# Rework of the Strassen–Winograd projection routine's product order and PSUM evacuation, with a new split of weight-staging slots and matching SBUF savings

A Trainium2 kernel in Tile, reviewed for correctness before it was run.

## The reference

~~~python
import math
import jax, jax.numpy as jnp
from jax import lax
import numpy as np
D_MODEL = 2048
BATCH = 1
SEQ = 512
DEPTH = 2
N_META = 16
CHUNK = 128
SUB = 16
EPS = 1e-6
RET_HEADS = 8
RET_DK = 128
RET_DV = 256
RET_QK = RET_HEADS * RET_DK
RET_W = RET_HEADS * RET_DV
ROPE_BASE = 10000.0
S5_W = 1024
S5_GH = 16
S5_G = S5_W // S5_GH
S5_P = 64
DT_MIN = 1e-3
DT_MAX = 1e-1
GLA_HEADS = 4
GLA_DK = 256
GLA_DV = 512
GLA_QK = GLA_HEADS * GLA_DK
GLA_W = GLA_HEADS * GLA_DV
GLA_RANK = 16
GLA_TAU = 16.0
IN_AB = 2 * RET_QK + 2 * RET_W + 2 * S5_W
OUT_AB = RET_W + S5_W
IN_C = 2 * GLA_QK + 2 * GLA_W + GLA_RANK
N_EVEN = (DEPTH + 1) // 2
N_ODD = DEPTH // 2
kernel_name = "hybrid_retention_s5_gla_meta"
def _rmsnorm(x, w):
    xf = x.astype(jnp.float32)
    y = xf * lax.rsqrt(jnp.mean(xf * xf, axis=-1, keepdims=True) + EPS)
    return (y * w.astype(jnp.float32)).astype(x.dtype)
def _head_rmsnorm(o, w):
    y = o * lax.rsqrt(jnp.mean(o * o, axis=-1, keepdims=True) + EPS)
    b, l, hh, d = o.shape
    return y.reshape(b, l, hh * d) * w.astype(jnp.float32)
def _rope(t, cos, sin):
    half = t.shape[-1] // 2
    t1, t2 = t[..., :half], t[..., half:]
    c, s = cos[None, :, None, :], sin[None, :, None, :]
    return jnp.concatenate([t1 * c - t2 * s, t1 * s + t2 * c], axis=-1)
def _to_chunks(t):
    t = jnp.pad(t, ((0, 0), (CHUNK - N_META, 0), (0, 0), (0, 0)))
    b, lp, hh, d = t.shape
    return t.reshape(b, lp // CHUNK, CHUNK, hh, d).transpose(0, 3, 1, 2, 4)
def _from_chunks(t):
    b, hh, n, c, d = t.shape
    return t.transpose(0, 2, 3, 1, 4).reshape(b, n * c, hh, d)[:, CHUNK - N_META:]
def _retention(q, k, v):
    qc, kc, vc = _to_chunks(q), _to_chunks(k), _to_chunks(v)
    bsz = qc.shape[0]
    log_g = jnp.log1p(-jnp.exp2(-5.0 - jnp.arange(RET_HEADS, dtype=jnp.float32)))
    idx = jnp.arange(CHUNK, dtype=jnp.float32)
    diff = idx[:, None] - idx[None, :]
    causal = diff >= 0
    decay = jnp.where(causal, jnp.exp(log_g[:, None, None] * jnp.maximum(diff, 0.0)), 0.0)
    scores = jnp.einsum('bhnid,bhnjd->bhnij', qc, kc) * decay[None, :, None]
    o_intra = jnp.einsum('bhnij,bhnjv->bhniv', scores, vc)
    k_w = kc * jnp.exp(log_g[:, None] * (CHUNK - 1 - idx))[None, :, None, :, None]
    kv = jnp.einsum('bhnjd,bhnjv->nbhdv', k_w, vc)
    g_chunk = jnp.exp(log_g * CHUNK)[None, :, None, None]
    def step(s, kv_n):
        return s * g_chunk + kv_n, s
    s0 = jnp.zeros((bsz, RET_HEADS, RET_DK, RET_DV), jnp.float32)
    _, s_prev = lax.scan(step, s0, kv)
    q_w = qc * jnp.exp(log_g[:, None] * (idx + 1.0))[None, :, None, :, None]
    o_inter = jnp.einsum('bhnid,nbhdv->bhniv', q_w, s_prev)
    return _from_chunks(o_intra + o_inter)
def _s5(u, lam_re, lam_im, log_dt, b_re, b_im, c_re, c_im, d, w_glu):
    bsz, L, _ = u.shape
    lam_re = lam_re.astype(jnp.float32); lam_im = lam_im.astype(jnp.float32)
    dt = jnp.exp(log_dt.astype(jnp.float32))[:, None]
    mag = jnp.exp(lam_re * dt)
    ab_re, ab_im = mag * jnp.cos(lam_im * dt), mag * jnp.sin(lam_im * dt)
    den = lam_re * lam_re + lam_im * lam_im
    nr, ni = ab_re - 1.0, ab_im
    f_re = (nr * lam_re + ni * lam_im) / den
    f_im = (ni * lam_re - nr * lam_im) / den
    b_re = b_re.astype(jnp.float32); b_im = b_im.astype(jnp.float32)
    bb_re = f_re[..., None] * b_re - f_im[..., None] * b_im
    bb_im = f_re[..., None] * b_im + f_im[..., None] * b_re
    ug = u.reshape(bsz, L, S5_G, S5_GH)
    bu_re = jnp.einsum('blgh,gph->lbgp', ug, bb_re)
    bu_im = jnp.einsum('blgh,gph->lbgp', ug, bb_im)
    a_re = jnp.broadcast_to(ab_re, bu_re.shape)
    a_im = jnp.broadcast_to(ab_im, bu_im.shape)
    def combine(e1, e2):
        a1r, a1i, b1r, b1i = e1
        a2r, a2i, b2r, b2i = e2
        return (a2r * a1r - a2i * a1i,
                a2r * a1i + a2i * a1r,
                a2r * b1r - a2i * b1i + b2r,
                a2r * b1i + a2i * b1r + b2i)
    _, _, x_re, x_im = lax.associative_scan(combine, (a_re, a_im, bu_re, bu_im), axis=0)
    y = (jnp.einsum('lbgp,ghp->blgh', x_re, c_re.astype(jnp.float32))
         - jnp.einsum('lbgp,ghp->blgh', x_im, c_im.astype(jnp.float32)))
    y = y.reshape(bsz, L, S5_W) + d.astype(jnp.float32) * u
    y = jax.nn.gelu(y)
    return y * jax.nn.sigmoid(y @ w_glu.astype(jnp.float32))
def _gla(q, k, v, log_a):
    qc, kc, vc, gc = _to_chunks(q), _to_chunks(k), _to_chunks(v), _to_chunks(log_a)
    bsz, hh, n, c, dk = qc.shape
    dv = vc.shape[-1]
    nsub = CHUNK // SUB
    b = jnp.cumsum(gc, axis=3)
    b_last = b[:, :, :, -1]
    kv = jnp.einsum('bhnjd,bhnjv->nbhdv', kc * jnp.exp(b_last[:, :, :, None] - b), vc)
    dec = jnp.exp(b_last).transpose(2, 0, 1, 3)
    def step(s, inp):
        kv_n, dec_n = inp
        return s * dec_n[..., None] + kv_n, s
    s0 = jnp.zeros((bsz, hh, dk, dv), jnp.float32)
    _, s_prev = lax.scan(step, s0, (kv, dec))
    o_inter = jnp.einsum('bhnid,nbhdv->bhniv', qc * jnp.exp(b), s_prev)
    bs = b.reshape(bsz, hh, n, nsub, SUB, dk)
    qs = qc.reshape(bsz, hh, n, nsub, SUB, dk)
    ks = kc.reshape(bsz, hh, n, nsub, SUB, dk)
    vs = vc.reshape(bsz, hh, n, nsub, SUB, dv)
    b_ref = jnp.concatenate([jnp.zeros_like(bs[:, :, :, :1, 0]), bs[:, :, :, :-1, -1]], axis=3)
    q_hat = qs * jnp.exp(bs - b_ref[:, :, :, :, None])
    j_pos = jnp.arange(CHUNK)
    before = j_pos[None, :] < (jnp.arange(nsub) * SUB)[:, None]
    expo = jnp.where(before[:, :, None], b_ref[:, :, :, :, None] - b[:, :, :, None], -jnp.inf)
    k_hat = kc[:, :, :, None] * jnp.exp(expo)
    s_cross = jnp.einsum('bhnsid,bhnsjd->bhnsij', q_hat, k_hat)
    o_cross = jnp.einsum('bhnsij,bhnjv->bhnsiv', s_cross, vc)
    tri = jnp.arange(SUB)[:, None] >= jnp.arange(SUB)[None, :]
    expo_d = jnp.where(tri[:, :, None], bs[:, :, :, :, :, None] - bs[:, :, :, :, None], -jnp.inf)
    s_diag = jnp.einsum('bhnsid,bhnsjd,bhnsijd->bhnsij', qs, ks, jnp.exp(expo_d))
    o_diag = jnp.einsum('bhnsij,bhnsjv->bhnsiv', s_diag, vs)
    o_intra = (o_cross + o_diag).reshape(bsz, hh, n, c, dv)
    return _from_chunks(o_intra + o_inter)
def _mixer_ab(h, w_in, ret_norm_w, lam_re, lam_im, log_dt, b_re, b_im, c_re, c_im, d, w_glu, w_out, cos, sin):
    bsz, L, _ = h.shape
    proj = (h @ w_in).astype(jnp.float32)
    q, k, v, z_a, u, z_b = jnp.split(
        proj, [RET_QK, 2 * RET_QK, 2 * RET_QK + RET_W, 2 * RET_QK + 2 * RET_W,
               2 * RET_QK + 2 * RET_W + S5_W], axis=-1)
    q = _rope(q.reshape(bsz, L, RET_HEADS, RET_DK), cos, sin)
    k = _rope(k.reshape(bsz, L, RET_HEADS, RET_DK), cos, sin) * (RET_DK ** -0.5)
    v = v.reshape(bsz, L, RET_HEADS, RET_DV)
    o_a = _head_rmsnorm(_retention(q, k, v), ret_norm_w) * jax.nn.silu(z_a)
    o_b = _s5(u, lam_re, lam_im, log_dt, b_re, b_im, c_re, c_im, d, w_glu) * jax.nn.silu(z_b)
    return jnp.concatenate([o_a, o_b], axis=-1).astype(h.dtype) @ w_out
def _mixer_c(h, w_in, w_gate, b_gate, norm_w, w_out):
    bsz, L, _ = h.shape
    proj = (h @ w_in).astype(jnp.float32)
    q, k, v, z, g_low = jnp.split(
        proj, [GLA_QK, 2 * GLA_QK, 2 * GLA_QK + GLA_W, 2 * GLA_QK + 2 * GLA_W], axis=-1)
    log_a = jax.nn.log_sigmoid(g_low @ w_gate.astype(jnp.float32) + b_gate.astype(jnp.float32)) / GLA_TAU
    o = _gla(q.reshape(bsz, L, GLA_HEADS, GLA_DK) * (GLA_DK ** -0.5),
             k.reshape(bsz, L, GLA_HEADS, GLA_DK),
             v.reshape(bsz, L, GLA_HEADS, GLA_DV),
             log_a.reshape(bsz, L, GLA_HEADS, GLA_DK))
    o = _head_rmsnorm(o, norm_w) * jax.nn.silu(z)
    return o.astype(h.dtype) @ w_out
def setup_inputs(seed: int = 0) -> dict:
    key = jax.random.key(seed)
    ks = jax.random.split(key, 24)
    f32 = jnp.float32
    def nrm(k, shape, scale):
        return jax.random.normal(k, shape, f32) * scale
    return {
        "x": nrm(ks[0], (BATCH, SEQ, D_MODEL), 1.0),
        "meta": nrm(ks[1], (N_META, D_MODEL), 1.0),
        "norm_ab_w": 1.0 + nrm(ks[2], (N_EVEN, D_MODEL), 0.02),
        "w_in_ab": nrm(ks[3], (N_EVEN, D_MODEL, IN_AB), D_MODEL ** -0.5),
        "ret_norm_w": 1.0 + nrm(ks[4], (N_EVEN, RET_W), 0.02),
        "s5_lam_re": -0.5 + nrm(ks[5], (N_EVEN, S5_G, S5_P), 0.01),
        "s5_lam_im": math.pi * jnp.arange(S5_P, dtype=f32) + nrm(ks[6], (N_EVEN, S5_G, S5_P), 0.01),
        "s5_log_dt": jax.random.uniform(ks[7], (N_EVEN, S5_G), f32, math.log(DT_MIN), math.log(DT_MAX)),
        "s5_b_re": nrm(ks[8], (N_EVEN, S5_G, S5_P, S5_GH), (2 * S5_GH) ** -0.5),
        "s5_b_im": nrm(ks[9], (N_EVEN, S5_G, S5_P, S5_GH), (2 * S5_GH) ** -0.5),
        "s5_c_re": nrm(ks[10], (N_EVEN, S5_G, S5_GH, S5_P), S5_P ** -0.5),
        "s5_c_im": nrm(ks[11], (N_EVEN, S5_G, S5_GH, S5_P), S5_P ** -0.5),
        "s5_d": nrm(ks[12], (N_EVEN, S5_W), 1.0),
        "s5_w_glu": nrm(ks[13], (N_EVEN, S5_W, S5_W), S5_W ** -0.5),
        "w_out_ab": nrm(ks[14], (N_EVEN, OUT_AB, D_MODEL), OUT_AB ** -0.5),
        "norm_c_w": 1.0 + nrm(ks[15], (N_ODD, D_MODEL), 0.02),
        "w_in_c": nrm(ks[16], (N_ODD, D_MODEL, IN_C), D_MODEL ** -0.5),
        "gla_w_gate": nrm(ks[17], (N_ODD, GLA_RANK, GLA_QK), GLA_RANK ** -0.5),
        "gla_b_gate": nrm(ks[18], (N_ODD, GLA_QK), 0.1),
        "gla_norm_w": 1.0 + nrm(ks[19], (N_ODD, GLA_W), 0.02),
        "w_out_c": nrm(ks[20], (N_ODD, GLA_W, D_MODEL), GLA_W ** -0.5),
        "final_norm_w": 1.0 + nrm(ks[21], (D_MODEL,), 0.02),
    }
def reference(x, meta, norm_ab_w, w_in_ab, ret_norm_w, s5_lam_re, s5_lam_im, s5_log_dt,
              s5_b_re, s5_b_im, s5_c_re, s5_c_im, s5_d, s5_w_glu, w_out_ab,
              norm_c_w, w_in_c, gla_w_gate, gla_b_gate, gla_norm_w, w_out_c, final_norm_w):
    bsz = x.shape[0]
    h = jnp.concatenate(
        [jnp.broadcast_to(meta.astype(x.dtype)[None], (bsz, N_META, D_MODEL)), x], axis=1)
    L = h.shape[1]
    pos = jnp.arange(L, dtype=jnp.float32)
    inv_freq = jnp.power(ROPE_BASE, -jnp.arange(0, RET_DK, 2, dtype=jnp.float32) / RET_DK)
    ang = pos[:, None] * inv_freq[None, :]
    cos, sin = jnp.cos(ang), jnp.sin(ang)
    for layer in range(DEPTH):
        i = layer // 2
        if layer % 2 == 0:
            h = h + _mixer_ab(_rmsnorm(h, norm_ab_w[i]), w_in_ab[i], ret_norm_w[i],
                              s5_lam_re[i], s5_lam_im[i], s5_log_dt[i], s5_b_re[i], s5_b_im[i],
                              s5_c_re[i], s5_c_im[i], s5_d[i], s5_w_glu[i], w_out_ab[i], cos, sin)
        else:
            h = h + _mixer_c(_rmsnorm(h, norm_c_w[i]), w_in_c[i], gla_w_gate[i], gla_b_gate[i],
                             gla_norm_w[i], w_out_c[i])
    return _rmsnorm(h, final_norm_w)[:, N_META:]
_drawn_inputs = setup_inputs
def setup_inputs(seed=0):
    import zlib
    import numpy as np
    out = dict(_drawn_inputs(seed))
    spreads = {}
    factors = {'ret_norm_w': 5.05,
     's5_lam_re': 64.0,
     's5_lam_im': 38.4,
     's5_log_dt': 38.736,
     's5_b_re': 54.208,
     's5_b_im': 53.624,
     's5_c_re': 54.256,
     's5_c_im': 54.384,
     'norm_c_w': 2.833,
     'gla_b_gate': 2.754,
     'gla_norm_w': 18.443,
     'final_norm_w': 7.649}
    for name, (base, spread) in spreads.items():
        noise = np.random.default_rng([zlib.crc32(name.encode()), seed]).standard_normal(out[name].shape)
        drawn = base * np.exp(spread * noise) if base else spread * noise
        out[name] = __import__('jax').numpy.asarray(drawn.astype(out[name].dtype))
    for name, factor in factors.items():
        out[name] = (out[name] * factor).astype(out[name].dtype)
    return out
~~~

## The kernel before

This version deadlocked:

~~~text
DeadlockException: Deadlock detected!
Tile wr_430 (needed by I-431, InstDMACopy from kernel.py::165) is waiting for a slot of tag 'wr' (without tag= or offset=, a tile's tag is its name) of pool 'wk' (bufs=3); all of that tag's slots are held by wr_424, wr_426, wr_428.
Tile wr_988 (needed by I-989, InstDMACopy from kernel.py::165) is waiting for a slot of tag 'wr' (without tag= or offset=, a tile's tag is its name) of pool 'wpl' (bufs=3); all of that tag's slots are held by wr_651, wr_653, wr_986.
If the tiles on a line above must be live at the same time, raise bufs= for their tag or give some of them another tag.
  line 1330, in kernel: with tile.TileContext(nc) as tc:
~~~

Parts that the change does not touch are left out, as marked.

~~~python
import math
from contextlib import ExitStack
import numpy as np
import concourse.bass as bass
import concourse.tile as tile
from concourse import mybir
from concourse._compat import with_exitstack
F32 = mybir.dt.float32
F32R = mybir.dt.float32r
I32 = mybir.dt.int32
AF = mybir.ActivationFunctionType
ALU = mybir.AluOpType
AX = mybir.AxisListType
PSUM = bass.MemoryType.PSUM
DRAM = bass.MemoryType.DRAM
P = 128
D = 2048
KT = D // P
META = 16
SEQ = 512
L = META + SEQ
HALF = L // 2
NCH = SEQ // P
EPS = 1e-6
RH, RDK, RDV = 8, 128, 256
GH, GDK, GDV = 4, 256, 512
NG, GC, NP = 64, 16, 64
T = 8
NC8 = L // T
NPAIR = NG // 2
C_Q, C_K, C_V, C_ZA, C_U, C_ZB = 0, 1024, 2048, 4096, 6144, 7168
D_Q, D_K, D_V, D_Z, D_G = 0, 1024, 2048, 4096, 6144
GR = 16
MAGIC = 12582912.0
def host_tables():
# ... lines 36 to 55 left out
    for sz in (64, 32, 16, 8, 4, 2, 1):
        col = []
        for b in range(P // (2 * sz)):
            for u in range(sz):
                m = (i // (2 * sz) == b) & (i % (2 * sz) < sz)
                col.append(m)
        levels.append(np.stack(col, 1))
    cst1 = np.concatenate(levels + [np.eye(P)], 1)
    cst = np.concatenate([ident, hmask], 1)
    return {k: np.ascontiguousarray(v.astype(f)) for k, v in dict(cst=cst, cst0=cst0, cst1=cst1).items()}
@with_exitstack
def tile_hybrid(ctx: ExitStack, tc: tile.TileContext, d: dict, out: bass.AP, dbg=None):
    nc = tc.nc
    V, A, PE, G = nc.vector, nc.scalar, nc.tensor, nc.gpsimd
    dma = nc.sync.dma_start
    dmab = nc.gpsimd.dma_start
    es = ctx.enter_context
    cpool = es(tc.tile_pool(name="cpool", bufs=1, side="left"))
    wk = es(tc.tile_pool(name="wk", bufs=1, side="left"))
    dpool = es(tc.tile_pool(name="dpool", bufs=1, space=DRAM))
    psm = es(tc.tile_pool(name="psm", bufs=2, space=PSUM))
    psx = es(tc.tile_pool(name="psx", bufs=4, space=PSUM))
    def mx(name):
        return psx.tile([P, 512], F32, name=name, tag="mx")
    def open_pool(name, side, **kw):
        cm = tc.tile_pool(name=name, bufs=1, side=side, **kw)
        return cm.__enter__(), lambda: cm.__exit__(None, None, None)
    cst = cpool.tile([P, P + GC], F32, name="cst")
    ident = cst[:, :P]
    hmask = cst[:, P:P + GC]
    NV = 64
    voff = {}
    wv0 = cpool.tile([P, KT], F32, name="wv0")
    wv = cpool.tile([P, NV], F32, name="wv")
    wvn = cpool.tile([P, KT], F32, name="wvn")
# ... lines 91 to 94 left out
    rb = cpool.tile([P, L], F32, name="rb")
    A2 = cpool.tile([P, 2, 2, NPAIR], F32, name="A2")
    zcol = cpool.tile([P, 1], F32, name="zcol")
    V.memset(zcol, 0.0)
    def rsqrt(pool, ms, shape, np_, tag):
        v = pool.tile(shape, F32, name="rs_v", tag=tag + "v")
        V.tensor_scalar(v[:np_], ms, EPS, None, op0=ALU.add)
        y = pool.tile(shape, F32, name="rs_y", tag=tag + "y", bufs=2)
        V.tensor_scalar(y.bitcast(I32)[:np_], v.bitcast(I32)[:np_], -0.5, 1597463007.0, op0=ALU.mult, op1=ALU.add)
        for _ in range(3):
            t = pool.tile(shape, F32, name="rs_t", tag=tag + "t")
            V.scalar_tensor_tensor(t[:np_], y[:np_], -0.5, y[:np_], op0=ALU.mult, op1=ALU.mult)
            V.tensor_tensor(t[:np_], t[:np_], v[:np_], op=ALU.mult)
            y2 = pool.tile(shape, F32, name="rs_y", tag=tag + "y", bufs=2)
# ... lines 109 to 111 left out
    WPRI = 3000
    def ts(o, i, s1, s2, op0, op1=None):
        if op1 is None:
            V.tensor_scalar(o, i, s1, None, op0=op0)
        else:
            V.tensor_scalar(o, i, s1, s2, op0=op0, op1=op1)
    def tt(o, a, b, op):
        V.tensor_tensor(o, a, b, op=op)
    def stt(o, a, s, b, op0, op1):
        V.scalar_tensor_tensor(o, a, s, b, op0=op0, op1=op1)
    WPRI = 3000
    def early():
        return tc.high_priority(offset=WPRI)
    def halves(ap):
        return ap.rearrange("p (a b) -> p a b", a=2)
    def toks(c):
        return slice(META + c * P, META + (c + 1) * P)
    rbh = halves(rb)
    BASE = {"wr": 3, "wh": 2, "wl": 2}
    MORE = {"wr": 3, "wh": 1, "wl": 1}
    count = {}
    wplus = [None]
    def wtile(tag, dt):
        n = count.get(tag, 0)
        count[tag] = n + 1
        nb, ne = BASE[tag], MORE[tag] if wplus[0] is not None else 0
        pool, bufs = (wk, nb) if n % (nb + ne) < nb else (wplus[0], ne)
        return pool.tile([P, 8 * P], dt, name=tag, tag=tag, bufs=bufs)
    def hl(src):
        wh, wl = wtile("wh", F32R), wtile("wl", F32R)
        A.copy(wh, src)
        tt(wl, src, wh.bitcast(F32), ALU.subtract)
        return wh, wl
    B11, B21, T1, T2, B22, T3, T4 = range(7)
    HI, LO = {}, {}
    def open_parts(pool):
        for o in range(7):
            HI[o] = pool.tile([P, 8, HALF], F32R, name=f"bh{o}")
            LO[o] = pool.tile([P, 8, HALF], F32R, name=f"bl{o}")
# ... lines 151 to 154 left out
    def put_lo(o, src, ks):
        tt(LO[o][:, ks, :], src, f32(HI[o], ks), ALU.subtract)
    def put(o, src, ks):
        put_hi(o, src, ks)
        put_lo(o, src, ks)
    def wino(wsrc, col, wn, post, q=dma):
        with early():
            raw = []
            for r, c in ((0, 0), (8, 0), (0, 1), (8, 1)):
                wr = wtile("wr", F32)
                q(wr.rearrange("p (k m) -> p k m", k=8),
                  wsrc[r * P:(r + 8) * P, col + c * P:col + (c + 1) * P].rearrange("(k p) m -> p k m", p=P))
                raw.append(wr)
            a11, a12, a21, a22 = raw
            def comb(x, y, op):
                s = wn.tile([P, 8 * P], F32, name="S", tag="S", bufs=3)
                tt(s, x, y, op)
                return s
            w11 = hl(a11)
            s1 = comb(a21, a22, ALU.add)
            w12 = hl(a12)
            s3 = comb(a11, a21, ALU.subtract)
            s2 = comb(s1, a11, ALU.subtract)
            ws1 = hl(s1)
            ws2 = hl(s2)
            s4 = comb(a12, s2, ALU.subtract)
            ws4 = hl(s4)
            ws3 = hl(s3)
            w22 = hl(a22)
        zx = psm.tile([P, 2, 512], F32, name="zx", tag="mm")
        Z, X = zx[:, 0, :HALF], zx[:, 1, :HALF]
        Y, W = mx("py")[:, :HALF], mx("pw")[:, :HALF]
        def mm(acc, w, o, start):
            wh, wl = (t.rearrange("p (k m) -> p k m", k=8) for t in w)
            for k in range(8):
                xh, xl = HI[o][:, k, :], LO[o][:, k, :]
                for pi, (a, b) in enumerate(((wh, xh), (wh, xl), (wl, xh))):
                    PE.matmul(acc, a[:, k, :], b, start=(start and k == 0 and pi == 0), stop=(k == 7 and pi == 2))
        oa, ob = (wn.tile([P, L], F32, name="o", tag="o", bufs=4) for _ in range(2))
        oa1, oa2, ob1, ob2 = oa[:, :HALF], oa[:, HALF:], ob[:, :HALF], ob[:, HALF:]
        mm(Z, w11, B11, True)
        with early():
            A.copy(oa1, Z)
        mm(Y, w12, B21, True)
        with early():
            tt(oa1, Y, oa1, ALU.add)
        mm(X, ws1, T1, True)
        with early():
            A.copy(ob2, X)
        mm(Z, ws2, T2, False)
        with early():
            A.copy(oa2, Z)
        mm(X, ws4, B22, False)
        with early():
            tt(oa2, X, oa2, ALU.add)
        mm(Z, ws3, T3, False)
        with early():
            A.copy(ob1, Z)
            tt(ob2, ob1, ob2, ALU.add)
        mm(W, w22, T4, True)
        with early():
            tt(ob1, W, ob1, ALU.add)
            post(oa, col // P)
            post(ob, col // P + 1)
    def cpair(wsrc, row0, nk, c0, c1, xs, use, tok0=0, x0=0):
        blocks = []
        with early():
            for kc in range(nk // 4):
                wr = wtile("wr", F32)
                w4 = wr.rearrange("p (k j m) -> p k j m", k=4, j=2)
                rows = wsrc[row0 + kc * 512:row0 + (kc + 1) * 512, :]
                if c1 == c0 + 1:
                    dma(wr.rearrange("p (k m) -> p k m", k=4),
                        rows[:, c0 * P:(c0 + 2) * P].rearrange("(k p) m -> p k m", p=P))
                else:
                    for j, c in enumerate((c0, c1)):
                        dma(w4[:, :, j, :], rows[:, c * P:(c + 1) * P].rearrange("(k p) m -> p k m", p=P))
                blocks.append([t.rearrange("p (k j m) -> p k j m", k=4, j=2) for t in hl(wr)])
        for j, c in enumerate((c0, c1)):
            at = psm.tile([P, 2, 512], F32, name="acc", tag="mm")
            if tok0 == 0:
                acc = at[:, :, :HALF]
                runs = [(acc[:, hf, :], slice(x0 + hf * HALF, x0 + (hf + 1) * HALF)) for hf in range(2)]
            else:
                acc = halves(at[:, 0, :])
                runs = [(at[:, 0, :], slice(x0, x0 + SEQ))]
            for k in range(nk):
                wh, wl = blocks[k // 4]
                xh, xl = xs[k]
                for pi, (a, b) in enumerate(((wh, xh), (wh, xl), (wl, xh))):
                    for o, cols in runs:
                        PE.matmul(o, a[:, k % 4, j, :], b[:, cols],
                                  start=(k == 0 and pi == 0), stop=(k == nk - 1 and pi == 2))
            use(c, acc)
    TB = L // 6
    pj_d = dpool.tile([64, P, L], F32, name="pj_d")
    xw, close_xw = open_pool("xw", "left")
    open_parts(xw)
    wn, close_wn = open_pool("wn", "left")
    p0, close_p0 = open_pool("p0", "left")
    vrow0 = p0.tile([KT, P], F32, name="vrow0")
    A.dma_start(vrow0, d["norm_ab_w"].rearrange("o (k p) -> (o k) p", p=P))
    vrows = p0.tile([NV, P], F32, name="vrows")
# ... lines 258 to 267 left out
    ssq2 = cpool.tile([TB, 6, 2], F32, name="ssq2")
    ssq = cpool.tile([TB, 6], F32, name="ssq")
    with tc.high_priority(offset=10 * WPRI):
        dma(cst, d["cst"])
    pv = mx("pv")
    PE.transpose(pv[:, :KT], vrow0, ident[:KT, :KT])
    V.tensor_copy(wv0, pv[:, :KT])
    b11 = p0.tile([P, 8, HALF], F32, name="b11")
    def four(tag, bufs):
        return p0.tile([P, 4, HALF], F32, name=tag, tag=tag, bufs=bufs)
    for hf, q in ((0, 0), (0, 1), (1, 0), (1, 1)):
        xt = []
        for j in range(3):
            t = hf * 3 + j
            x_ = p0.tile([TB, 8 * P], F32, name="xt", tag="xt", bufs=4)
            cs_ = slice(q * 8 * P, (q + 1) * 8 * P)
            with tc.high_priority(offset=10 * WPRI):
                if t == 0:
                    dma(x_[0:META], d["meta"][:, cs_])
# ... lines 287 to 290 left out
        for kg in range(2):
            ks = slice(kg * 4, kg * 4 + 4)
            r = b11[:, ks, :] if (hf, q) == (0, 0) else four("r", 2)
            for i in range(4):
                k = kg * 4 + i
# ... lines 296 to 299 left out
                if k % 2:
                    ts(r[:, i, :], pt[:, :HALF], w_, None, ALU.mult)
                else:
                    A.activation(r[:, i, :], pt[:, :HALF], AF.Copy, scale=w_)
            if (hf, q) == (0, 0):
                put(B11, r, ks)
            elif (hf, q) == (0, 1):
                put(B21, r, ks)
            elif (hf, q) == (1, 0):
                tt(r, r, b11[:, ks, :], ALU.subtract)
                put(T1, r, ks)
            else:
                put(B22, r, ks)
                t2 = four("t2", 1)
                tt(t2, r, f32(HI[T1], ks), ALU.subtract)
                tt(t2, t2, f32(LO[T1], ks), ALU.subtract)
                put(T2, t2, ks)
                t3 = four("r", 2)
                tt(t3, t2, b11[:, ks, :], ALU.subtract)
                put(T3, t3, ks)
                t4 = four("r", 2)
                tt(t4, f32(HI[B21], ks), t2, ALU.subtract)
                tt(t4, t4, f32(LO[B21], ks), ALU.add)
                put(T4, t4, ks)
        for j in range(3):
            t = hf * 3 + j
# ... lines 326 to 338 left out
    for t in range(6):
        rsb = p0.tile([TB, P], F32, name="rsb", tag="rsb", bufs=2)
        V.tensor_copy(rsb, rs[:, t:t + 1].to_broadcast([TB, P]))
        PE.matmul(pr[t // 3][:, (t % 3) * TB:(t % 3 + 1) * TB], rsb, ident[:TB, :TB], start=True, stop=True)
    for hf in range(2):
        V.tensor_copy(rb[:, hf * HALF:(hf + 1) * HALF], pr[hf][:, :HALF])
    close_p0()
    wpl, close_wpl = open_pool("wpl", "left")
    w_in = d["w_in_ab"][0]
    w_out = d["w_out_ab"][0]
    u_d = dpool.tile([NG * GC, T, NC8], F32, name="u_d")
    pt_d = dpool.tile([8, 2, P, 4, P], F32, name="pt_d")
    k_d = dpool.tile([8, P, 8, T * GC], F32, name="k_d")
    y_d = dpool.tile([8, P, 8, NC8], F32, name="y_d")
    ca_d = dpool.tile([8, 2, NP, 2, 4, T * GC], F32, name="ca_d")
    x_d = dpool.tile([8, 2, NP, 2, 4, NC8], F32, name="x_d")
    yg_d = dpool.tile([8, P, L], F32, name="yg_d")
    def s5_tables():
        s5p, close_s5p = open_pool("s5p", "right")
        pw = s5p.tile([P, T + 1, 2, NPAIR], F32, name="pw")
        bb = [s5p.tile([P, NPAIR, GC], F32, name=f"bb{j}") for j in range(2)]
        sda, close_sda = open_pool("sda", "right")
        af = sda.tile([P, 4, NPAIR], F32, name="af")
        sd, close_sd = open_pool("sd", "right")
        zero = sd.tile([P, T * GC], F32, name="zero")
        V.memset(zero, 0.0)
        for b4 in range(8):
            dmab(k_d[b4], zero.unsqueeze(1).to_broadcast([P, 8, T * GC]))
        NQ = 32
        def sm(shape=None, dt=F32):
            return sd.tile(shape or [NQ, P], dt, name="z", tag="z", bufs=12)
        lr = sd.tile([NQ, P], F32, name="lr")
        li = sd.tile([NQ, P], F32, name="li")
        ld = sd.tile([NQ, 2], F32, name="ld")
# ... lines 373 to 375 left out
        def dexp(o, x, shape):
            xc, n, r, p, n1, n2 = (sm(shape) for _ in range(6))
            ts(xc, x, 89.0, -104.0, ALU.min, ALU.max)
            ts(n, xc, 1.4426950408889634, MAGIC, ALU.mult, ALU.add)
            ts(n, n, MAGIC, None, ALU.subtract)
            stt(r, n, -0.693145751953125, xc, ALU.mult, ALU.add)
            stt(r, n, -1.42860682030941723e-6, r, ALU.mult, ALU.add)
            ts(p, r, 1.0 / 5040, None, ALU.mult)
            for c in (720, 120, 24, 6, 2, 1):
                stt(p, p, 1.0 / c, r, ALU.add, ALU.mult)
            ts(p, p, 1.0, None, ALU.add)
            ts(n1, n, 0.5, MAGIC, ALU.mult, ALU.add)
            ts(n1, n1, MAGIC, None, ALU.subtract)
            tt(n2, n, n1, ALU.subtract)
            for q in (n1, n2):
# ... lines 391 to 398 left out
        mag, th = sd.tile([NQ, P], F32, name="mag"), sm()
# ... lines 400 to 402 left out
        tr = sd.tile([NQ, P], F32, name="tr")
# ... lines 404 to 411 left out
        sn, hs = sd.tile([NQ, P], F32, name="sn"), sd.tile([NQ, P], F32, name="hs")
        A.activation(sn, tr, AF.Sin)
        A.activation(hs, tr, AF.Sin, scale=0.5)
        abf = sd.tile([NQ, 4, P], F32, name="abf")
# ... lines 416 to 445 left out
        def cmul(dst, a, b, n):
            bb_ = [b[:, j:j + 1, :].to_broadcast([P, n, NPAIR]) if n > 1 else b[:, j:j + 1, :] for j in range(2)]
            for j in range(2):
                q = sd.tile([P, 4, NPAIR], F32, name="cm", tag="cm", bufs=2)[:, :n]
# ... lines 450 to 462 left out
        bt = [sd2.tile([P, NPAIR, GC], F32, name="bt", tag="tmp", bufs=3) for j in range(2)]
# ... lines 464 to 468 left out
        for j in range(2):
            q = sd2.tile([P, NPAIR, GC], F32, name="bq", tag="tmp", bufs=3)
# ... lines 471 to 480 left out
        for b4 in range(8):
            ps_ = slice(b4 * 4, b4 * 4 + 4)
            for j in range(2):
                o = s1.tile([P, 4, T, GC], F32, name="p1", tag="big", bufs=2)
                q = s1.tile([P, 4, T, GC], F32, name="p1q", tag="tmp", bufs=1)
# ... lines 486 to 492 left out
                w = s1.tile([P, 4, P], F32, name="P1T", tag="P1T", bufs=2)
# ... lines 494 to 498 left out
        CT = [sk.tile([P, NPAIR, GC], F32, name=f"CT{j}") for j in range(2)]
        for j, nm in enumerate(("s5_c_re", "s5_c_im")):
            csrc = d[nm][0].rearrange("(m g) h p -> m (g h) p", g=8)
            for mg in range(2):
                cl = sk.tile([P, 4, T + 1, GC], F32, name="cl", tag="CA", bufs=2)
# ... lines 504 to 513 left out
        bd = [sk.tile([P, 4, 2, GC], F32, name=f"bd{j}") for j in range(2)]
        for j in range(2):
            G.memset(bd[j], 0.0)
        for b4 in range(8):
            ps_ = slice(b4 * 4, b4 * 4 + 4)
            CA = []
            for j in range(2):
                o = sk.tile([P, 4, T + 1, GC], F32, name="CA", tag="CA", bufs=2)
                q = sk.tile([P, 4, T + 1, GC], F32, name="CAq", tag="tmp", bufs=1)
# ... lines 523 to 544 left out
            kt = sk.tile([P, T * GC], F32, name="kt", tag="kt", bufs=1)
# ... lines 546 to 561 left out
    def put_u(o, n):
        ut = wn.tile([P, T, NC8], F32, name="ut", tag="o", bufs=4)
# ... lines 564 to 584 left out
    h = [hp.tile([P, L], F32, name=f"h{k}") for k in range(KT)]
    opool, close_opool = open_pool("opool", "left")
    s5a, close_s5a = open_pool("s5a", "left")
    r0a, close_r0a = open_pool("r0a", "right")
    r0b, close_r0b = open_pool("r0b", "right")
    cst0 = r0a.tile([P, 2 * L + RH * P + 3 * RH + P], F32, name="cst0")
    o0 = 2 * L
# ... lines 592 to 599 left out
    St = s5a.tile([P, 2, NPAIR, NC8], F32, name="St")
    U = s5a.tile([P, NG, NC8], F32, name="U")
    hx, close_hx = open_pool("hx", "left")
    for m in range(2):
        gs = slice(m * 32, (m + 1) * 32)
# ... lines 605 to 607 left out
    for b4 in range(8):
        ps_ = slice(b4 * 4, b4 * 4 + 4)
        for j in range(2):
            w = hx.tile([P, 4, P], F32, name="P1T", tag="P1T", bufs=3)
            dma(w, pt_d[b4, j])
            po = mx("po")
            for r in range(4):
                for g in range(2):
                    PE.matmul(po[g * NP:(g + 1) * NP, r * NC8:(r + 1) * NC8], w[:, r, g * NP:(g + 1) * NP],
                              U[:, (b4 * 4 + r) * 2 + g, :], start=True, stop=True)
            A.copy(St[:, j, ps_, :], po[:, :4 * NC8].rearrange("p (r c) -> p r c", r=4))
    for f4 in range(4):
        fs = slice(f4 * 512, (f4 + 1) * 512)
        xc = hx.tile([P, NCH, 512], F32, name="xc", tag="xc", bufs=1)
        xm = hx.tile([META, 512], F32, name="xm", tag="xm", bufs=1)
# ... lines 623 to 633 left out
    close_hx()
    s2, close_s2 = open_pool("s2", "left")
    NP3 = 2
    def scan(lo, hi):
        for c in range(lo, min(hi, NC8 - 1)):
            prev = St[:, :, :, c - 1]
            q1 = s2.tile([P, 2, NPAIR], F32, name="sc1", tag="sc", bufs=4)
            q2 = s2.tile([P, 2, NPAIR], F32, name="sc2", tag="sc", bufs=4)
# ... lines 642 to 650 left out
    def s5_load(b4):
        p3 = s2.tile([P, 8, T * GC], F32, name="p3", tag="p3", bufs=NP3)
        ca = s2.tile([P, 2, 4, T * GC], F32, name="ca", tag="ca", bufs=NP3)
        dma(p3, k_d[b4])
        dma(ca, ca_d[b4].rearrange("j p g r f -> (j p) g r f"))
        s5_in[b4] = p3, ca
    def s5_out(b4):
        if b4 == 0:
            for b in range(2):
                state_out(b)
        p3, ca = s5_in.pop(b4)
        xs = s2.tile([P, 2, 4, NC8], F32, name="xs", tag="xs", bufs=2)
        dmab(xs, x_d[b4].rearrange("j p g r c -> (j p) g r c"))
        if b4 < 6:
            state_out(b4 + 2)
        Y = s2.tile([P, 8, NC8], F32, name="Y", tag="Y", bufs=2)
        py = [mx("py0"), mx("py1")]
        for r in range(4):
            for g in range(2):
                hs = (slice(0, 64), slice(64, P))
                for ms in hs:
                    PE.matmul(py[g][ms, r * NC8:(r + 1) * NC8], p3[:, 2 * r + g, ms],
                              U[:, (b4 * 4 + r) * 2 + g, :], start=True, stop=False)
                for ms in hs:
                    PE.matmul(py[g][ms, r * NC8 + 1:(r + 1) * NC8], ca[:, g, r, ms],
                              xs[:, g, r, :NC8 - 1], start=False, stop=True)
        for g in range(2):
            A.copy(Y.rearrange("p (r g) c -> p r g c", g=2)[:, :, g, :],
                   py[g][:, :4 * NC8].rearrange("p (r c) -> p r c", r=4))
        dmab(y_d[b4], Y)
        if b4 + NP3 < 8:
            s5_load(b4 + NP3)
    def add_h(c, acc):
        hv = halves(h[c])
        with early():
            tt(hv, acc, hv, ALU.add)
    def split(pool, src, n, tag, bufs):
        oh = pool.tile([P, n], F32R, name="oh", tag=tag + "h", bufs=bufs)
        ol = pool.tile([P, n], F32R, name="ol", tag=tag + "l", bufs=bufs)
# ... lines 690 to 693 left out
    SK = 64 + META
    def stacked(pool, name, n):
        t = pool.tile([SK, n], F32R, name=name)
        V.tensor_copy(t, zcol[:SK].to_broadcast([SK, n]))
        return t
    def stack_a(t, src, scale=None):
# ... lines 700 to 706 left out
        else:
            stt(t[S2], src, scale, t.bitcast(F32)[S0], ALU.mult, ALU.subtract)
    def stack_b(t, src):
        for rows in (S0, S2):
# ... lines 711 to 714 left out
    def rope(n, decay=None):
        q = r0a.tile([P, L], F32, name="q", tag="qk", bufs=4)
        sw = r0a.tile([P, L], F32, name="sw", tag="vf", bufs=3)
# ... lines 718 to 728 left out
    def ret_load(hd):
        k_ = rope(C_K // P + hd)
        q_ = rope(C_Q // P + hd, qdec[:, hd, :])
        vt = r0b.tile([P, NCH, RDV], F32, name="vt", tag="vt", bufs=1)
        for j in range(2):
            fs = slice(j * P, (j + 1) * P)
            vf = r0a.tile([P, L], F32, name="vf", tag="vf", bufs=3)
# ... lines 736 to 744 left out
        for j in range(2):
            z = r0b.tile([P, L], F32, name="sz", tag="sz", bufs=4)
# ... lines 747 to 749 left out
    def ret_mix(hd, k_, q_, vt, vtm, sz):
        kw = r0b.tile([P, NCH - 1, P], F32, name="kw", tag="kw", bufs=1)
# ... lines 752 to 757 left out
        st = r0b.tile([P, NCH, P], F32, name="st", tag="st", bufs=2)
        stm = r0b.tile([META, META], F32, name="stm", tag="stm", bufs=1)
# ... lines 760 to 768 left out
        on = r0b.tile([P, NCH, RDV], F32, name="on", tag="on", bufs=1)
        onm = r0b.tile([META, RDV], F32, name="onm", tag="onm", bufs=1)
        sq = r0b.tile([P, NCH + 1], F32, name="sq", tag="sq", bufs=2)
# ... lines 772 to 775 left out
        S = None
        for c in range(NCH):
# ... lines 778 to 782 left out
            S2 = r0b.tile([P, RDV], F32, name="S", tag="S", bufs=2)
# ... lines 784 to 787 left out
            S = S2
# ... lines 789 to 792 left out
        jk = r0b.tile([P, RDV], F32, name="jk", tag="jk", bufs=1)
# ... lines 794 to 802 left out
    def ret_fin(hd, O, on, onm, sz):
        for j in range(2):
# ... lines 805 to 808 left out
            of = r0a.tile([P, L], F32, name="of", tag="vf", bufs=3)
# ... lines 810 to 815 left out
    O = []
# ... lines 817 to 821 left out
    def gelu(m):
        yt = fpool.tile([P, T, NC8], F32, name="yt", tag="yt", bufs=2)
        for t in range(T):
            dmab(yt[:, t, :], y_d[m, t * GC:(t + 1) * GC].rearrange("h g c -> g h c"))
        yg = fpool.tile([P, L], F32, name="yg", tag="yt", bufs=2)
        A.activation(yg.rearrange("p (c t) -> p c t", t=T), yt.rearrange("p t c -> p c t"), AF.Gelu_apprx_tanh)
        dmab(yg_d[m], yg)
    for g in range(4):
        cur, O = O, []
        box = {}
        for m in range(0, KT, 2):
            if g < 3:
# ... lines 834 to 836 left out
                elif m in (4, 12):
                    ret_fin(box[0][0], O, *box[0][1])
            if g == 0 and m in (2, 10):
                scan(33 + 16 * (m // 8), 49 + 17 * (m // 8))
            if g in (1, 2) and m % 4 == 2:
                s5_out((g - 1) * 4 + m // 4)
            if g == 3:
                gelu(m // 2)
            cpair(w_out, g * 2 * RDV, 4, m, m + 1, cur, add_h)
        if g == 2:
            close_s2()
            close_s5a()
            fpool, close_fpool = open_pool("fpool", "left")
    close_fpool()
    close_r0b()
    close_r0a()
    o2p, close_o2p = open_pool("o2p", "right")
    r1p, close_r1p = open_pool("r1p", "right")
    yhl = []
    for m in range(8):
        yg = r1p.tile([P, L], F32, name="yg", tag="f", bufs=6)
        dmab(yg, yg_d[m])
        yhl.append(split(r1p, yg, L, "y", 8))
    def glu(m0, pool, O):
        zs = {}
        for m in (m0, m0 + 1):
            z = r1p.tile([P, L], F32, name="zb", tag="f", bufs=6)
            dmab(z, pj_d[C_ZB // P + m])
            yg = r1p.tile([P, L], F32, name="yg", tag="f", bufs=6)
# ... lines 866 to 868 left out
        def use(m, acc):
            sg = r1p.tile([P, L], F32, name="sg", tag="f", bufs=6)
            with early():
                A.activation(halves(sg), acc, AF.Sigmoid)
            tt(sg, zs[m], sg, ALU.mult)
            O.append(split(pool, sg, L, "O", 8 if pool is opool else 4))
# ... lines 875 to 883 left out
    close_opool()
    xw, close_xw = open_pool("xw2", "left")
    open_parts(xw)
    fin, close_fin = open_pool("fin", "right")
    h_d = dpool.tile([KT, P, L], F32, name="h_d")
    sqa = xw.tile([P, L], F32, name="sqa")
    def finish(k, acc):
        add_h(k, acc)
        dmab(h_d[k], h[k])
        if k == 0:
            A.activation(sqa, h[k], AF.Square)
        else:
            s = fin.tile([P, L], F32, name="s", tag="s", bufs=2)
            A.activation(s, h[k], AF.Square)
            tt(sqa, sqa, s, ALU.add)
        if k < 8:
            return
        j = k - 8
        w1, w2 = vec("norm_c_w", j), vec("norm_c_w", j + 8)
        n1 = wvn[:, j:j + 1]
        h11, h12, h21, h22 = (h[i][:, e * HALF:(e + 1) * HALF] for i in (j, k) for e in range(2))
        def tmp(nm):
            return fin.tile([P, HALF], F32, name=nm, tag=nm, bufs=1)
        def put_scaled(o, src, w):
            A.activation(HI[o][:, j, :], src, AF.Copy, scale=w)
            stt(LO[o][:, j, :], src, w, f32(HI[o], j), ALU.mult, ALU.subtract)
        put_scaled(B11, h11, w1)
        put_scaled(B21, h21, w2)
        dt1, x22, t2 = tmp("dt1"), tmp("x22"), tmp("t2")
        tt(dt1, h12, h11, ALU.subtract)
        A.activation(x22, h22, AF.Copy, scale=w2)
        put_scaled(T1, dt1, w1)
        stt(t2, dt1, n1, x22, ALU.mult, ALU.add)
        put(T2, t2, j)
        put(B22, x22, j)
        stt(x22, h12, n1, x22, ALU.mult, ALU.add)
        stt(t2, h21, w2, t2, ALU.mult, ALU.subtract)
        put(T3, x22, j)
        put(T4, t2, j)
    for m in range(8):
        cpair(w_out, RDV * RH + 512, 4, m, m + 8, Ob, finish)
    close_fin()
    close_o2p()
    close_hp()
    wpl, close_wpl = open_pool("wpl2", "left")
    wplus[0] = wpl
    wn, close_wn = open_pool("wn2", "left")
    w_in = d["w_in_c"][0]
    w_out = d["w_out_c"][0]
    gz, close_gz = open_pool("gz", "right")
    one = cpool.tile([P, 1], F32, name="one")
    V.memset(one, 1.0)
    g_d = dpool.tile([GR, L], F32, name="g_d")
    pk_d = dpool.tile([48, P, L], F32, name="pk_d")
    GM = 32 + GR
    wr = gz.tile([P, KT, GR], F32, name="wrg")
    dma(wr, d["w_in_c"][0, :, D_G:D_G + GR].rearrange("(k p) m -> p k m", p=P))
    wgc = gz.tile([P, KT, GM], F32R, name="wgc")
    V.tensor_copy(wgc[:, :, GR:32], zcol.unsqueeze(2).to_broadcast([P, KT, 32 - GR]))
    A.copy(wgc[:, :, :GR], wr)
    tt(wgc[:, :, 32:], wr, wgc.bitcast(F32)[:, :, :GR], ALU.subtract)
    accg = psm.tile([P, 2, 512], F32, name="accg", tag="mm")
    for hf, os in enumerate(((B11, B21), (B11, T1, B22))):
        todo = [(0 if o in (B11, T1) else 8, o) for o in os]
        for i, (k0, o) in enumerate(todo):
            for k in range(8):
                for pi, x in enumerate((HI[o], LO[o])):
                    PE.matmul(accg[:GM, hf, :HALF], wgc[:, k0 + k, :], x[:, k, :],
                              start=(i + k + pi == 0), stop=(i == len(todo) - 1 and k == 7 and pi == 1))
    accg = accg[:, :, :HALF]
    pq = mx("pq")
    sq = cpool.tile([P, NCH + 1], F32, name="sq1")
    V.memset(sq, 0.0)
    for c in range(NCH):
        PE.matmul(pq[:, c:c + 1], sqa[:, toks(c)], one, start=True, stop=True)
    PE.matmul(pq[:META, NCH:NCH + 1], sqa[:, :META], one, start=True, stop=True)
    ts(sq[:, :NCH], pq[:, :NCH], 1.0 / D, None, ALU.mult)
    ts(sq[:META, NCH:], pq[:META, NCH:NCH + 1], 1.0 / D, None, ALU.mult)
    rs = rsqrt(cpool, sq, [P, NCH + 1], P, "rs2")
    rsb = gz.tile([P, NCH + 1, P], F32, name="rsb")
    V.tensor_copy(rsb, rs.unsqueeze(2).to_broadcast([P, NCH + 1, P]))
    pr, prm = mx("pr"), mx("prm")
    for c in range(NCH):
        PE.matmul(pr[:, c * P:(c + 1) * P], rsb[:, c, :], ident, start=True, stop=True)
    PE.matmul(prm[:, :META], rsb[:META, NCH, :], ident[:META, :META], start=True, stop=True)
    A.copy(rb[:, META:], pr)
    A.copy(rb[:, :META], prm[:, :META])
    g_ = gz.tile([GR, L], F32, name="g_")
# ... lines 972 to 979 left out
    def put_q1(o, n):
        stt(o, o, 1.0 / 16, rb, ALU.mult, ALU.mult)
        dmab(pk_d[n], o)
    def put_z1(o, n):
        tt(o, o, rb, ALU.mult)
        A.activation(o, o, AF.Silu)
        dmab(pk_d[n], o)
    for c0, np_, post in ((D_K, 8, put_v1), (D_Q, 8, put_q1), (D_V, 16, put_v1), (D_Z, 16, put_z1)):
        for j in range(0, np_, 2):
            wino(w_in, c0 + j * P, wn, post)
    close_wn()
    close_wpl()
    wplus[0] = None
    close_xw()
    hpool, close_hpool = open_pool("hpool", "left")
    vx, close_vx = open_pool("vx", "left")
    gp, close_gp = open_pool("gp", "right")
    NL, NT = 7, 7
    cst1 = gp.tile([P, NL * 64 + P], F32, name="cst1")
    dma(cst1, d["cst1"])
    lmask = [cst1[:, j * 64:(j + 1) * 64].bitcast(I32) for j in range(NL)]
    dmask = cst1[:, NL * 64:NL * 64 + P].bitcast(I32)
    def gt(name, tag, bufs, shape=None):
        return gp.tile(shape or [P, L], F32, name=name, tag=tag, bufs=bufs)
    wg, kwm, vtm = stacked(gp, "wg", GDK), stacked(gp, "kwm", GDK), stacked(gp, "vtm", GDV)
    glow = stacked(gp, "glow", L)
    g_ = gt("g_", "tmp", NT)[:GR]
    dmab(g_, g_d)
    stack_b(glow, g_)
    h = []
    for k in range(KT):
        t = hpool.tile([P, SEQ], F32, name=f"h{k}")
# ... lines 1012 to 1017 left out
    def last_weights(f4):
        for k in range(4):
            tag, bufs = (("q", 2), ("S", 2))[k % 2]
            wr = gt("wr", tag, bufs, [P, 512])
            r = (GH - 1) * GDV + k * P
            dma(wr, w_out[r:r + P, f4 * 512:(f4 + 1) * 512])
            if f4 * k == 9:
                wh, wl = (gt("w_", f"kwt{i}", 1, [P, 512]).bitcast(F32R) for i in range(2))
            else:
                wh, wl = (lw.tile([P, 512], F32R, name=f"w{nm}{f4}{k}") for nm in "hl")
            A.copy(wh, wr)
            tt(wl, wr, wh.bitcast(F32), ALU.subtract)
            w3[f4].append((wh, wl))
    def last_norm():
        for f4, (tag, bufs) in enumerate((("k", 2), ("k", 2), ("b", 2), ("b", 2))):
# ... lines 1033 to 1062 left out
    def gate(hd, on, zs):
        O = []
# ... lines 1065 to 1083 left out
    def gate_weights(hd):
        wr = gt("wr", "tmp", NT)[:GR, :GDK]
        dma(wr, d["gla_w_gate"][0, :, hd * GDK:(hd + 1) * GDK])
        stack_a(wg, wr)
    def add_h1(m, acc):
        hv = halves(h[m])
        with early():
# ... lines 1091 to 1093 left out
    for hd in range(GH):
# ... lines 1095 to 1127 left out
        if done is not None:
            O = gate(*done)
# ... lines 1130 to 1184 left out
        NK = META + (NCH - 1) * P
# ... lines 1186 to 1206 left out
        if parts == 2:
            vt = [vx.tile([P, NCH, GDV], F32, name="vt", tag=f"vt{i}") for i in range(2)]
# ... lines 1209 to 1234 left out
        S = []
# ... lines 1236 to 1245 left out
        for c in range(NCH):
            cs_ = slice(c * P, (c + 1) * P)
            if c > 0:
                for j in range(2):
                    pkv = mx("pkv")
                    products(pkv, [([t[:, c - 1, j * P:(j + 1) * P] for t in kwt], [t[:, c - 1, :] for t in vt])])
                    stt(S[j], S[j], decs[j][:, c - 1:c], pkv, ALU.mult, ALU.add)
            if parts == 2:
                for j in range(2):
                    evac(Ss[j], S[j])
            po = mx("po")
            products(po, [([t[:, cs_] for t in sts], [t[:, c, :] for t in vt])] +
                     [([t[:, cs_] for t in qss[j]], Ss[j]) for j in range(2)])
            o = gt("on", "tmp", NT, [P, GDV])
            A.copy(o, po)
            jk = gt("jk", "tmp", NT, [P, GDV])
            A.activation(jk, o, AF.Square, accum_out=sq[:, c:c + 1])
            on.append(o)
# ... lines 1264 to 1271 left out
        if hd == GH - 2:
            close_vx()
            lw, close_lw = open_pool("lw", "left")
    for m in range(0, KT, 2):
        cpair(w_out, (GH - 2) * GDV, 4, m, m + 1, O, add_h1, tok0=META)
# ... lines 1277 to 1286 left out
    for c in range(NCH):
        cs_ = slice(c * P, (c + 1) * P)
        hw = []
        for f4 in range(4):
            acc = mx("last")
            for k in range(4):
                (oh, ol), (wh, wl) = outstage[k], w3[f4][k]
                for pi, (a, b) in enumerate(((oh, wh), (ol, wh), (oh, wl))):
                    PE.matmul(acc, a[:, cs_], b, start=(k == 0 and pi == 0), stop=(k == 3 and pi == 2))
            ht = h[f4 * 4 + c]
            tt(ht, acc, ht, ALU.add)
            jk = gt("jk", "st", 1, [P, 512])
            A.activation(jk, ht, AF.Square, accum_out=ssq[:, c, f4:f4 + 1])
            o = gt("hw", "tmp", NT, [P, 512])
            tt(o, ht, wb[f4][:, :512], ALU.mult)
            hw.append(o)
# ... lines 1303 to 1309 left out
            else:
                ts(o, o, rs, None, ALU.mult)
            dma(out[0, cs_, f4 * 512:(f4 + 1) * 512], o)
    close_lw()
    close_gp()
    close_hpool()
_INS = ["x", "meta", "norm_ab_w", "w_in_ab", "ret_norm_w", "s5_lam_re", "s5_lam_im", "s5_log_dt",
        "s5_b_re", "s5_b_im", "s5_c_re", "s5_c_im", "s5_d", "s5_w_glu", "w_out_ab",
        "norm_c_w", "w_in_c", "gla_w_gate", "gla_b_gate", "gla_norm_w", "w_out_c", "final_norm_w"]
def kernel(**inputs):
    import concourse.bacc as _bacc
    from concourse.bass_utils import run_bass_kernel_spmd as _run
    nc = _bacc.Bacc("TRN2", target_bir_lowering=False, num_devices=1)
    arrays, args = {}, {}
    data = {name: np.ascontiguousarray(inputs[name]) for name in _INS}
    data.update(host_tables())
    for name, a in data.items():
        arrays[f"in_{name}_dram"] = a
        args[name] = nc.dram_tensor(f"in_{name}_dram", a.shape, mybir.dt.from_np(a.dtype), kind="ExternalInput").ap()
    out = nc.dram_tensor("out_dram", (1, SEQ, D), F32, kind="ExternalOutput").ap()
    with tile.TileContext(nc) as tc:
        tile_hybrid(tc, args, out)
    r = _run(nc, [arrays], core_ids=[0])
    return r.results[0]["out_dram"]
~~~

## The change

The projection routine `wino` needs four raw weight blocks live at once, so the base weight pool now holds four `wr` slots and the auxiliary pool two. Each of the seven Winograd products gets its own PSUM region, and the combinations are formed in the SBUF output tiles, which lets the first output column block be posted before the last product. The 4 KiB added to the base pool is recovered by reusing temporaries in the input stage and the layer boundary, and by single-buffering `xs`, `Y` and `s`. The base pool is closed and reopened with three `wr` slots for the GLA phase.

~~~diff
--- before.py
+++ after.py
@@ -70,17 +70,17 @@
     dma = nc.sync.dma_start
     dmab = nc.gpsimd.dma_start
     es = ctx.enter_context
     cpool = es(tc.tile_pool(name="cpool", bufs=1, side="left"))
-    wk = es(tc.tile_pool(name="wk", bufs=1, side="left"))
     dpool = es(tc.tile_pool(name="dpool", bufs=1, space=DRAM))
     psm = es(tc.tile_pool(name="psm", bufs=2, space=PSUM))
     psx = es(tc.tile_pool(name="psx", bufs=4, space=PSUM))
     def mx(name):
         return psx.tile([P, 512], F32, name=name, tag="mx")
     def open_pool(name, side, **kw):
         cm = tc.tile_pool(name=name, bufs=1, side=side, **kw)
         return cm.__enter__(), lambda: cm.__exit__(None, None, None)
+    wk, close_wk = open_pool("wk", "left")
     cst = cpool.tile([P, P + GC], F32, name="cst")
     ident = cst[:, :P]
     hmask = cst[:, P:P + GC]
     NV = 64
@@ -126,10 +126,10 @@
         return ap.rearrange("p (a b) -> p a b", a=2)
     def toks(c):
         return slice(META + c * P, META + (c + 1) * P)
     rbh = halves(rb)
-    BASE = {"wr": 3, "wh": 2, "wl": 2}
-    MORE = {"wr": 3, "wh": 1, "wl": 1}
+    BASE = {"wr": 4, "wh": 2, "wl": 2}
+    MORE = {"wr": 2, "wh": 1, "wl": 1}
     count = {}
     wplus = [None]
     def wtile(tag, dt):
         n = count.get(tag, 0)
@@ -176,46 +176,48 @@
             s3 = comb(a11, a21, ALU.subtract)
             s2 = comb(s1, a11, ALU.subtract)
             ws1 = hl(s1)
             ws2 = hl(s2)
+            ws3 = hl(s3)
             s4 = comb(a12, s2, ALU.subtract)
             ws4 = hl(s4)
-            ws3 = hl(s3)
             w22 = hl(a22)
-        zx = psm.tile([P, 2, 512], F32, name="zx", tag="mm")
-        Z, X = zx[:, 0, :HALF], zx[:, 1, :HALF]
-        Y, W = mx("py")[:, :HALF], mx("pw")[:, :HALF]
-        def mm(acc, w, o, start):
+        z1, z2 = (psm.tile([P, 2, 512], F32, name="zx", tag="mm") for _ in range(2))
+        p1, p6, p5, p7 = z1[:, 0, :HALF], z1[:, 1, :HALF], z2[:, 0, :HALF], z2[:, 1, :HALF]
+        def mm(acc, w, o):
             wh, wl = (t.rearrange("p (k m) -> p k m", k=8) for t in w)
             for k in range(8):
                 xh, xl = HI[o][:, k, :], LO[o][:, k, :]
                 for pi, (a, b) in enumerate(((wh, xh), (wh, xl), (wl, xh))):
-                    PE.matmul(acc, a[:, k, :], b, start=(start and k == 0 and pi == 0), stop=(k == 7 and pi == 2))
+                    PE.matmul(acc, a[:, k, :], b, start=(k == 0 and pi == 0), stop=(k == 7 and pi == 2))
         oa, ob = (wn.tile([P, L], F32, name="o", tag="o", bufs=4) for _ in range(2))
         oa1, oa2, ob1, ob2 = oa[:, :HALF], oa[:, HALF:], ob[:, :HALF], ob[:, HALF:]
-        mm(Z, w11, B11, True)
+        mm(p1, w11, B11)
         with early():
-            A.copy(oa1, Z)
-        mm(Y, w12, B21, True)
+            A.copy(oa1, p1)
+        p2 = mx("p2")[:, :HALF]
+        mm(p2, w12, B21)
+        mm(p5, ws1, T1)
         with early():
-            tt(oa1, Y, oa1, ALU.add)
-        mm(X, ws1, T1, True)
+            A.copy(oa2, p5)
+        mm(p6, ws2, T2)
         with early():
-            A.copy(ob2, X)
-        mm(Z, ws2, T2, False)
+            tt(ob1, p6, oa1, ALU.add)
+            tt(oa1, p2, oa1, ALU.add)
+            tt(oa2, oa2, ob1, ALU.add)
+        mm(p7, ws3, T3)
         with early():
-            A.copy(oa2, Z)
-        mm(X, ws4, B22, False)
+            tt(ob2, p7, oa2, ALU.add)
+            tt(ob1, p7, ob1, ALU.add)
+        p3 = mx("p3")[:, :HALF]
+        mm(p3, ws4, B22)
         with early():
-            tt(oa2, X, oa2, ALU.add)
-        mm(Z, ws3, T3, False)
+            tt(oa2, p3, oa2, ALU.add)
+            post(oa, col // P)
+        p4 = mx("p4")[:, :HALF]
+        mm(p4, w22, T4)
         with early():
-            A.copy(ob1, Z)
-            tt(ob2, ob1, ob2, ALU.add)
-        mm(W, w22, T4, True)
-        with early():
-            tt(ob1, W, ob1, ALU.add)
-            post(oa, col // P)
+            tt(ob1, p4, ob1, ALU.add)
             post(ob, col // P + 1)
     def cpair(wsrc, row0, nk, c0, c1, xs, use, tok0=0, x0=0):
         blocks = []
         with early():
@@ -309,9 +311,9 @@
                 tt(r, r, b11[:, ks, :], ALU.subtract)
                 put(T1, r, ks)
             else:
                 put(B22, r, ks)
-                t2 = four("t2", 1)
+                t2 = r
                 tt(t2, r, f32(HI[T1], ks), ALU.subtract)
                 tt(t2, t2, f32(LO[T1], ks), ALU.subtract)
                 put(T2, t2, ks)
                 t3 = four("r", 2)
@@ -658,13 +660,13 @@
         if b4 == 0:
             for b in range(2):
                 state_out(b)
         p3, ca = s5_in.pop(b4)
-        xs = s2.tile([P, 2, 4, NC8], F32, name="xs", tag="xs", bufs=2)
+        xs = s2.tile([P, 2, 4, NC8], F32, name="xs", tag="xs", bufs=1)
         dmab(xs, x_d[b4].rearrange("j p g r c -> (j p) g r c"))
         if b4 < 6:
             state_out(b4 + 2)
-        Y = s2.tile([P, 8, NC8], F32, name="Y", tag="Y", bufs=2)
+        Y = s2.tile([P, 8, NC8], F32, name="Y", tag="Y", bufs=1)
         py = [mx("py0"), mx("py1")]
         for r in range(4):
             for g in range(2):
                 hs = (slice(0, 64), slice(64, P))
@@ -892,9 +894,9 @@
         dmab(h_d[k], h[k])
         if k == 0:
             A.activation(sqa, h[k], AF.Square)
         else:
-            s = fin.tile([P, L], F32, name="s", tag="s", bufs=2)
+            s = fin.tile([P, L], F32, name="s", tag="s", bufs=1)
             A.activation(s, h[k], AF.Square)
             tt(sqa, sqa, s, ALU.add)
         if k < 8:
             return
@@ -908,19 +910,19 @@
             A.activation(HI[o][:, j, :], src, AF.Copy, scale=w)
             stt(LO[o][:, j, :], src, w, f32(HI[o], j), ALU.mult, ALU.subtract)
         put_scaled(B11, h11, w1)
         put_scaled(B21, h21, w2)
-        dt1, x22, t2 = tmp("dt1"), tmp("x22"), tmp("t2")
-        tt(dt1, h12, h11, ALU.subtract)
+        t, x22 = tmp("t"), tmp("x22")
+        tt(t, h12, h11, ALU.subtract)
         A.activation(x22, h22, AF.Copy, scale=w2)
-        put_scaled(T1, dt1, w1)
-        stt(t2, dt1, n1, x22, ALU.mult, ALU.add)
-        put(T2, t2, j)
+        put_scaled(T1, t, w1)
+        stt(t, t, n1, x22, ALU.mult, ALU.add)
+        put(T2, t, j)
         put(B22, x22, j)
         stt(x22, h12, n1, x22, ALU.mult, ALU.add)
-        stt(t2, h21, w2, t2, ALU.mult, ALU.subtract)
+        stt(t, h21, w2, t, ALU.mult, ALU.subtract)
         put(T3, x22, j)
-        put(T4, t2, j)
+        put(T4, t, j)
     for m in range(8):
         cpair(w_out, RDV * RH + 512, 4, m, m + 8, Ob, finish)
     close_fin()
     close_o2p()
@@ -990,8 +992,12 @@
     close_wn()
     close_wpl()
     wplus[0] = None
     close_xw()
+    close_wk()
+    wk, close_wk = open_pool("wk2", "left")
+    BASE["wr"] = 3
+    count.clear()
     hpool, close_hpool = open_pool("hpool", "left")
     vx, close_vx = open_pool("vx", "left")
     gp, close_gp = open_pool("gp", "right")
     NL, NT = 7, 7
@@ -1312,8 +1318,9 @@
             dma(out[0, cs_, f4 * 512:(f4 + 1) * 512], o)
     close_lw()
     close_gp()
     close_hpool()
+    close_wk()
 _INS = ["x", "meta", "norm_ab_w", "w_in_ab", "ret_norm_w", "s5_lam_re", "s5_lam_im", "s5_log_dt",
         "s5_b_re", "s5_b_im", "s5_c_re", "s5_c_im", "s5_d", "s5_w_glu", "w_out_ab",
         "norm_c_w", "w_in_c", "gla_w_gate", "gla_b_gate", "gla_norm_w", "w_out_c", "final_norm_w"]
 def kernel(**inputs):
~~~

## The check

The check is the build for the chip, then a run in the instruction-level simulator with its race detector on. The run must end, and the outputs must be finite and agree with the reference within bounds. The ways it can end:

A. it passes
B. a data race: two accesses to the same memory (SBUF, PSUM or DRAM) that nothing orders, a PSUM bank conflict among them
C. a semaphore race: a wait that different increments can meet, or an increment or clear that is not ordered with a wait and can change what the wait sees
D. deadlock or hang: instructions wait on each other for ever, whether the build finds the cycle, the simulator stops, or the run times out
E. NaN or inf turns up in an output or on the way
F. wrong values: finite, but they differ from the reference by more than the check allows
G. a read of memory that was never written or still holds another tile's data, or an access out of bounds
H. the build refuses the kernel: no space, an operand or instruction that the hardware rules do not allow, or a check of the builder such as low-precision accumulation
I. the chip stops the program with an error

## The review, before the run

**Raw weight slots.** `wino` loads a11, a12, a21 and a22 before any can be released. a11 and a12 stay live until `s2` and `s4`, which need `s1`, which needs a22. Four tiles in three slots therefore cannot progress, and that matches the `wr_430` line.
- With no auxiliary pool, `wk` now has 4 slots, so the first call fits.
- With it, the cycle is 6: residues 0–3 go to `wk` and 4–5 to the auxiliary pool. Any four consecutive counts put at most 4 and 2 there, whatever the starting count.
- The second reported line also closes. Calls at n=4..7 and n=8..11 place 4,5 then 10,11 in the auxiliary pool, and the first pair's release does not depend on the second.

**wh/wl.** All seven splits precede the matmuls in code, with 2 or 3 slots. With 2 slots, the third split waits for `mm(p1, w11, B11)`, which needs nothing later. The split order w11, w12, ws1, ws2, ws3, ws4, w22 now equals the product order, so the chain is acyclic.

**S, 3 slots.** When `s4` is written, s1 and s3 have no reader later in the code, and only s2 is still needed. Safe.

**o, 4 slots.** The first-write order is oa, ob, then at most two `ut`. That is four at worst.

**PSUM.** z1 and z2 take both `mm` slots, two banks each. p1/p6 and p5/p7 lie in separate banks because the middle stride is 512 fp32. p2, p3 and p4 use three of the four `mx` banks. Each product opens with its own start flag, so no group depends on another's written-bits. Each `tt` has at most one PSUM operand, within VectorE's limit as the Trainium skill's PSUM page gives it.

**Algebra.**
- ob1 = P6+P1 is taken before oa1 becomes P1+P2.
- oa2 = P5+U2, and ob2 = P7+oa2 is read before P3 is added. ob1 = U2+P7.
- T4 is stored as B21−T2, so `tt(ob1, p4, ob1, ALU.add)` has the right sign. All four output blocks match Winograd's form.

**Input stage.** `t2 = r` is overwritten after `put(B22, r, ks)`. Three `r` tiles share two slots. t4 is first written while r is still needed, so it must take t3's slot, which frees after `put(T3, t3, ks)`. This works because slots come from a free pool rather than strict rotation.

**Layer boundary.** `t` holds h12−h11 until T1 is stored, then T2, then B21−T2. The values equal the old ones. `s`, `xs` and `Y` at one buffer only serialize.

**Pools.** `wk` sits directly above `cpool` on the left. wn, wpl, xw, wk close in LIFO order, and `close_wk()` follows `close_hpool()` at the end. `wtile` sees the rebound `wk` through its closure. `BASE["wr"] = 3` applies only to the new pool, where `cpair` with nk=4 uses one `wr`.

**Space, the least trusted place.** `wk` grows by 4096 B.
- Input stage: saves 4224. S5 output stage: saves 2112+2112.
- Projection phases: the auxiliary pool shrinks by 4096. GLA phase: back to the old size.
- Layer boundary: saves only 2112+1056=3168, a net growth of 928.

The boundary total is wk 32768 + parts 118272 + sqa 2112 + hp 33792 + o2p 16896 + fin 4224 = 208064. The visible `cpool` tiles add about 3900, for roughly 211970. The Trainium skill's SBUF page gives about 208 KiB (212992) usable. It should fit with about 1 KB to spare, provided the omitted lines add little to `cpool`.

**Numerics.** The hi/lo three-term products are unchanged. Sums move from PSUM accumulation to fp32 VectorE adds, which is comparable. The earlier version never ran, so later parts carry some residual risk of another deadlock or an error beyond the bounds.

A 71%, B 3%, C 1%, D 8%, E 1%, F 6%, G 1%, H 8%, I 1%.

Forecast: A.

## The result

The version passed the check.

## Why

The pass settles the changed parts together. The nearest comparison is the version before, which stopped at build.

**Raw weight slots.** Both printed waiters come from `kernel.py::165`. Counting from the printed line marks, that is the load `q(wr.rearrange("p (k m) -> p k m", k=8),` in `wino`.
- In code order the holders wr_424, wr_426 and wr_428 come first and wr_430 last. They are two numbers apart, so only loads lie between them, and they are the four loads of one call.
- wr_430 (a22) needs a slot. a21 is held for `s1 = comb(a21, a22, ALU.add)`, which needs a22. a11 is held for `s2`, which needs s1. a12 is held for `s4`, which needs s2. No slot can be freed.
- All four tiles were assigned to `wk`. With the old split of three and three, four consecutive counts cannot all land there, so this call ran without the auxiliary pool.
- `BASE = {"wr": 4, "wh": 2, "wl": 2}` gives such a call its fourth slot. With both pools the cycle is six, and any four consecutive counts put at most four in `wk` and two in the other.

In the second printed line, wr_651 and wr_653 belong to an earlier pair of loads, while wr_986 and wr_988 are adjacent. Whether that stall was only a consequence of the first is not settled. Leaving `wk` at three and enlarging only the auxiliary pool would keep the first stall (not run).

**PSUM.** p1 and p6 lie in separate banks of z1, and p5 and p7 in separate banks of z2. Each group opens with `start=(k == 0 and pi == 0)`. A leftover start of False for p6, as the old code passed for the second product into Z, would have left the new region depending on earlier written-bits (not run).

**Order of sums.** `tt(ob1, p6, oa1, ALU.add)` takes P6+P1 before `tt(oa1, p2, oa1, ALU.add)` overwrites P1. `tt(ob2, p7, oa2, ALU.add)` reads oa2 before P3 is added. Swapping either pair gives finite wrong values (not run). T4 holds B21−T2, so p4 is added.

**Reused temporaries.** `t2 = r` is overwritten only after `put(B22, r, ks)`. t4's first write reads r, so t4 must take the slot that t3 frees after `put(T3, t3, ks)`. At the layer boundary, `put_scaled(T1, t, w1)` and `put(T2, t, j)` read t before each rewrite. Moving either overwrite ahead of its reader would store the wrong operand (not run).

**Pools and space.** `close_wk()` follows `close_xw()`, so the pool directly above `cpool` closes after those stacked on it. The build found space everywhere. The pass does not show how much was left, nor whether every saving was needed, since no version with one of them left out is shown.

## On a chip

The simulator pass gives no execution time: both `mm` slots now serve one `wino` call, and nothing shown measures the effect on speed. The Trainium skill's PSUM page describes a start clearing bits for a whole bank in the quadrants written. The code's one-bank-per-product layout does not rely on anything finer, but no chip run is shown.

## The review in hindsight

The forecast was right. The deciding step was the slot count: "With no auxiliary pool, `wk` now has 4 slots, so the first call fits", together with the cycle of six. That closed the printed deadlock with numbers. The algebra was also followed through the in-place updates and the sign of T4, which is one place where silent wrong values could have come from.

One step in the deadlock account is missing. "a11 and a12 stay live until `s2` and `s4`, which need `s1`, which needs a22" explains two of the three holders. The third is a21, held because `s1` itself reads it together with a22. The conclusion is unchanged.

Naming space as "the least trusted place" was reasonable: by the review's sum, the layer boundary grows by 928 bytes per partition and comes near the limit. The pass confirms that it fits, but not the estimated margin.

## What to carry to other kernels

When a routine loads several tiles of one tag, count how many must be live before the first can be released, and compare that with the slots in each pool that can serve the call, including calls made while an auxiliary pool is not in use. When tags are split over two pools by a running count, check every starting residue. When accumulation moves from PSUM into in-place SBUF sums, list each reader of an intermediate and confirm that it comes before the overwrite.
